# A change to a kernel

A Trainium2 kernel in raw Bass. Each change is traced through the code before it is run; then its result is given, and at the end why.

## The inputs

From the reference program:

~~~python
D_MODEL = 1024
BATCH = 1
SEQ = 512
DEPTH = 1
MEM_LEN = 256
CONV_CH = D_MODEL
CONV_K = 31
DIFF_HEADS = D_MODEL // 128
DIFF_HEAD_DIM = 64
DIFF_V_DIM = 2 * DIFF_HEAD_DIM
DIFF_WIDTH = DIFF_HEADS * DIFF_V_DIM
X_HEADS = 4
X_HEAD_DIM = D_MODEL // X_HEADS
X_WIDTH = X_HEADS * X_HEAD_DIM
N_BRANCH = 3
Q_BLOCK = 128
IN_SIZES = (
    2 * CONV_CH,
    CONV_CH,
    DIFF_WIDTH,
    DIFF_WIDTH,
    DIFF_WIDTH,
    DIFF_WIDTH,
    X_WIDTH,
    X_WIDTH,
    N_BRANCH * D_MODEL,
)
IN_COLS = sum(IN_SIZES)
IN_SPLITS = tuple(int(c) for c in np.cumsum(IN_SIZES)[:-1])
MIX_A = D_MODEL // 2
MIX_B = D_MODEL - MIX_A
CHUNK = 128
A_GROUPS = 4
A_GROUP_DIM = MIX_A // A_GROUPS
B_HEAD_DIM = 64
B_HEADS = MIX_B // B_HEAD_DIM
LORA_W = 64
LORA_A = 64
LORA_G = 160
RWKV_COLS = 3 * MIX_B + LORA_W + LORA_A + LORA_G
IN_COLS_2 = 2 * MIX_A + RWKV_COLS
FFN_HIDDEN = ((8 * D_MODEL + 3 * 256 - 1) // (3 * 256)) * 256
ALPHA = (2 * DEPTH) ** 0.25
LN_EPS = 1e-5
def setup_inputs(seed=0):
    out = dict(first_inputs(seed))
    for name, value in second_inputs(seed + 1).items():
        if name != "x":
            out[name + "_2"] = value
    return out
def setup_inputs(seed=0):
    import zlib
    import numpy as np
    out = dict(_drawn_inputs(seed))
    spreads = {}
    factors = {'mem_norm_g': 8.0,
     'conv_dw_b': 7.106,
     'conv_ln_g': 5.176,
     'conv_ln_b': 31.511,
     'diff_qn_g': 4.538,
     'diff_kn_g': 4.833,
     'lambda_q1': 3.237,
     'lambda_q2': 200.0,
     'diff_subln_g': 4.407,
     'x_qn_g': 8.0,
     'x_kn_g': 8.0,
     'emb_ln_b_2': 2.793,
     'b_ada_2': 4.839,
     'sg_ln_g_2': 29.589,
     'sg_ln_b_2': 64.0,
     'b_s_2': 7.138,
     'w_up_2': 8.0,
     'a0_2': 8.0,
     'a_up_2': 3.065,
     'k_k_2': 182.474,
     'k_a_2': 8.0,
     'r_k_2': 3.428,
     'lnx_g_2': 28.423,
     'lnx_b_2': 64.0,
     'ln1_b_2': 2.82,
     'ln2_b_2': 2.905}
    for name, (base, spread) in spreads.items():
        noise = np.random.default_rng([zlib.crc32(name.encode()), seed]).standard_normal(out[name].shape)
        drawn = base * np.exp(spread * noise) if base else spread * noise
        out[name] = __import__('jax').numpy.asarray(drawn.astype(out[name].dtype))
    for name, factor in factors.items():
        out[name] = (out[name] * factor).astype(out[name].dtype)
    return out
~~~

## The kernel

This version passes the check below. Parts that the changes do not touch are left out, as marked.

~~~python
import math
import numpy as np
import concourse.bass as bass
from concourse import mybir
FP32 = mybir.dt.float32
FP32R = mybir.dt.float32r
ACT = mybir.ActivationFunctionType
ALU = mybir.AluOpType
AX = mybir.AxisListType.X
P = 128
D = 1024
S = 512
M = 256
KT = D // P
TT = S // P
MT = M // P
# ... lines 17 to 25 left out
FFN = ((8 * D + 3 * 256 - 1) // (3 * 256)) * 256
FT = FFN // P
# ... lines 28 to 30 left out
UNIT = 1024
# ... lines 32 to 34 left out
RAW, SPLIT = 4, 3
LEAD = {1: 5, 2: 6}
# ... lines 37 to 61 left out
        for pair in range(KT // 2):
# ... lines 63 to 81 left out
    for half in range(2):
# ... lines 83 to 102 left out
    for half in range(2):
# ... lines 104 to 109 left out
    for half in range(2):
# ... lines 111 to 121 left out
TILES = {"xv": MT, "dv": TT, "w_out": TT, "pv": TT, "w_out_2": TT, "ffn_out": TT}
class Signal:
    def __init__(self, sem, step=1):
        self.sem, self.step, self.count, self.value, self.counting = sem, step, 0, {}, True
    def up(self, *key):
        self.count += self.step
        if self.counting:
            assert key not in self.value, key
            self.value[key] = self.count
        assert self.value[key] == self.count, key
        return self.sem, self.step
    def at(self, *key):
        return self.sem, self.value.get(key, 1) if self.counting else self.value[key]
    def again(self):
        self.count, self.counting = 0, False
class Chain:
    def __init__(self, sem):
        self.sem, self.count = sem, 0
    def up(self):
        self.count += 1
        return self.sem, 1
    def last(self):
        return self.sem, self.count
    def again(self):
        self.count = 0
# ... lines 147 to 149 left out
    def take(self, engine, signal, *key):
        if self.free is not None:
            engine.wait_ge(*self.free[0].at(*self.free[1]))
        self.free = (signal, key)
        return self.ap
# ... lines 155 to 157 left out
    def take(self, engine, use, signal, *key):
        place = self.places[self.uses % len(self.places)]
        self.uses += 1
        assert self.of.get(use, place.ap) is place.ap, use
        self.of[use] = place.ap
        return place.take(engine, signal, *key)
# ... lines 164 to 174 left out
        self.nc, self.at, self.end = nc, at, end
# ... lines 176 to 184 left out
def view(t):
    return t.bitcast(FP32)
# ... lines 187 to 192 left out
def build(nc, dram, out):
    plan = unit_plan()
    index = {entry[0]: n for n, entry in enumerate(plan)}
    weights_of = [n for n, entry in enumerate(plan) if entry[2] != "A"]
    turn_of = {u: n for n, u in enumerate(weights_of)}
# ... lines 198 to 210 left out
    parts = [usable.pair(f"weight{n}", [P, UNIT]) for n in range(SPLIT)]
    scratch = [usable(f"scratch{n}", [P, S]) for n in range(8)]
    ident = usable("ident", [P, P])
# ... lines 214 to 219 left out
    fold = usable("fold", [P, 4, KT])
# ... lines 221 to 231 left out
    h_T = here.pair("h_T", [P, KT, S])
# ... lines 233 to 246 left out
    mem_T = here.pair("mem_T", [P, KT, M])
# ... lines 248 to 256 left out
    x_in = [here(f"x_in{t}", [P, D]) for t in range(TT)]
    here = Map(nc, vx_at, END)
    mem_in = [here(f"mem_in{t}", [P, D]) for t in range(MT)]
    here = Map(nc, cross_at, END)
    distance = here("distance", [P, S])
    bias = [here(f"bias{n}", [P, S]) for n in range(2)]
# ... lines 263 to 272 left out
    x_rows = [second(f"x_rows{t}", [P, D]) for t in range(TT)]
# ... lines 274 to 290 left out
    h2_T = here.pair("h2_T", [P, KT, S])
# ... lines 292 to 306 left out
    h3_T = here.pair("h3_T", [P, KT, S])
    here = Map(nc, const_at, END)
    hidden = [here.pair(f"hidden{n}", [P, S]) for n in range(11)]
# ... lines 310 to 320 left out
    units, stats, side = bank_ring((0, 1, 2)), bank_ring((3,)), bank_ring((4, 5, 6, 7))
# ... lines 322 to 325 left out
    half_places, last_places = bank_ring((0, 1, 2, 3)), bank_ring(range(8))
    places = [Place(t[:, :]) for t in (*scratch, *more)]
    def place_ring(numbers, extra=()):
        rings.append(Ring([places[n] for n in numbers] + [Place(t[:, :]) for t in extra]))
        return rings[-1]
    conv_gate_ring, sq_ring, conv_r_ring = place_ring((0, 1)), place_ring((2, 3, 4)), place_ring((5,))
    silu_ring, norm_ring, norm_ring_q = place_ring((6, 7, 10)), place_ring((8, 9, 0, 1)), place_ring((8, 9))
# ... lines 333 to 339 stand in the diff
    change_ring = place_ring((), scratch[7:8])
    final_ring = place_ring((), (scratch[7], *scratch[0:4]))
    f_logw, f_a, f_sq, f_wall, s_sq, f_total, f_kk = scratch[0:7]
    gate_tiles = {2: scratch[0:2], 5: scratch[5:7]}
    def column(name, n=0):
        at = COLUMN_AT[name] + n
        return columns[:, at:at + 1]
# ... lines 347 to 355 left out
    EPS6, EPS5, EPSG, SHIFT = eps[:, 0:1], eps[:, 1:2], eps[:, 2:3], eps[:, 3:4]
    class Mix:
        def __init__(self, part):
            self.part = part
        def __getitem__(self, key):
            lanes, k, tokens = key
            return y_a[self.part][lanes, k, tokens] if k < FW else y_b[lanes, k - FW, self.part, tokens]
    def head_rows(m):
        return slice((m % 2) * HALF, (m % 2 + 1) * HALF)
    def cut(n, size=P):
        return slice(n * size, (n + 1) * size)
# ... lines 367 to 372 left out
    act_own = chain("act_own")
# ... lines 374 to 378 left out
    product = signal("product")
# ... lines 380 to 389 left out
    turned, turned_hi, turned_lo = signal("turned"), signal("turned_hi"), signal("turned_lo")
# ... lines 391 to 405 left out
    row_ready, row_stat, row_root = signal("row_ready"), signal("row_stat"), signal("row_root")
# ... lines 407 to 416 left out
    hidden_hi, hidden_lo = signal("ffn_hi"), signal("ffn_lo")
    moved = signal("residual_moved")
# ... lines 419 to 421 left out
        progress.update(hi=0, lo=0)
        table[0] = None
    def mm3(pe, o, lhs, rhs, start, stop):
        pe.matmul(o, lhs[0], rhs[0], start=start, stop=False)
        pe.matmul(o, lhs[0], rhs[1], start=False, stop=False)
        return pe.matmul(o, lhs[1], rhs[0], start=False, stop=stop)
    def activate(act, o, i, func, bias=0.0, scale=1.0, accum=None):
        if func in (ACT.Exp, ACT.Ln) and table[0] != LN_EXP:
            act.preload_act_table_set(LN_EXP)
            table[0] = LN_EXP
        elif func not in (ACT.Exp, ACT.Ln, ACT.Copy, ACT.Square, ACT.Identity):
            table[0] = func
        if accum is None:
            return act.activation(o, i, func, bias=bias, scale=scale)
        return act.activation(o, i, func, bias=bias, scale=scale, accum_out=accum)
# ... lines 437 to 439 left out
    def given_back(u):
        label = plan[u][0]
        if label[0] in TILES and label[0] != "ffn_out" and label[-1] == KT // 2 - 1:
            return product.at(*label[:-1], "tile", TILES[label[0]] - 1)
        return product.at(*label)
    def feed_hi(act, count=1):
        for _ in range(count):
            n = progress["hi"]
            if n == len(weights_of):
                return
            progress["hi"] += 1
            u = weights_of[n]
            act.wait_ge(*raw_loaded[u % RAW].at(u))
            if n >= SPLIT:
                act.wait_ge(*given_back(weights_of[n - SPLIT]))
            act.activation(parts[n % SPLIT][0][:, :], raw[u % RAW][:, :], ACT.Copy).then_inc(*weight_hi.up(u))
    def lo_ready(u):
        return weight_lo_pool.at(u) if u in by_pool else weight_lo.at(u)
    def split_lo(engine, u, ready):
        hi, lo = parts[turn_of[u] % SPLIT]
        engine.wait_ge(*weight_hi.at(u))
        engine.tensor_tensor(lo[:, :], raw[u % RAW][:, :], view(hi[:, :]), ALU.subtract).then_inc(*ready.up(u))
    def feed_lo(dve, count=1):
        for _ in range(count):
            while progress["lo"] < len(plan):
                u = progress["lo"]
                progress["lo"] += 1
                slot = raw[u % RAW][:, :]
                if plan[u][2] == "A":
                    _, v, k = plan[u][0]
                    dve.wait_ge(*raw_loaded[u % RAW].at(u))
                    if v == 0 and k == 0:
                        dve.wait_ge(*silu_row_ready.at())
                    dve.scalar_tensor_tensor(out=slot, in0=slot, scalar=1.0, in1=silu_row[:, :], op0=ALU.mult, op1=ALU.mult,
                                             accum_out=mod[:, v, k:k + 1]).then_inc(*ada_done.up(u))
                    continue
                if u not in by_pool:
                    split_lo(dve, u, weight_lo)
                break
# ... lines 479 to 540 left out
        for half in range(2):
# ... lines 542 to 590 left out
    def feature_unit(pe, label, bank, rhs, width=S, mid=None, ready=None):
        u = index[label]
        hi, lo = parts[turn_of[u] % SPLIT]
        pe.wait_ge(*lo_ready(u))
        for k in range(KT):
            if ready:
                pe.wait_ge(*ready(k))
            done = mm3(pe, bank[:, 0:width], (hi[:, cut(k)], lo[:, cut(k)]), (rhs[0][:, k, 0:width], rhs[1][:, k, 0:width]),
                       k == 0, k == KT - 1)
            if k == KT // 2 - 1 and mid:
                mid()
        done.then_inc(*product.up(*label))
    def token_unit(pe, label, pair, out_banks, lhs, bank_of):
        u = index[(*label, pair)]
        hi, lo = parts[turn_of[u] % SPLIT]
        tiles, last = TILES[label[0]], pair == KT // 2 - 1
        pe.wait_ge(*lo_ready(u))
        for t in range(tiles):
            if pair == 0:
                out_banks.append(bank_of(t))
            for j in range(2):
                k = 2 * pair + j
                done = mm3(pe, out_banks[t], (lhs[0][:, k, cut(t)], lhs[1][:, k, cut(t)]),
                           (hi[:, cut(j, 512)], lo[:, cut(j, 512)]), k == 0, k == KT - 1)
            if last:
# ... lines 616 to 646 stand in the diff
        pe_keys(pe)
        for d in range(KT):
            feature_unit(pe, ("proj", 0, d), unit_bank(pe, ("proj", 0, d)), branch,
                         ready=(lambda k: branch_lo.at("conv", k)) if d == 0 else None)
# ... lines 651 to 658 left out
        bank = stats.take(pe, "mean", conv_centred, KT - 1) if n == 0 else stats["mean"]
        pe.wait_ge(*conv_done.at(n))
        done = pe.matmul(bank, ones_all[:, :], conv[:, n, :], start=n == 0, stop=n == KT - 1)
# ... lines 662 to 664 left out
        bank = stats.take(pe, "conv_sq", conv_r) if n == 0 else stats["conv_sq"]
        pe.wait_ge(*conv_sq.at(n))
        pe.matmul(bank, ones_all[:, :], sq_ring["conv", n], start=n == 0, stop=n == KT - 1).then_inc(*conv_summed.up(n))
    def pe_keys(pe):
        def key_sum(h):
            bank = (key_sums if h < 2 else stats).take(pe, ("k_sum", h), norm_r, "xk", h)
            for c in range(2):
# ... lines 672 to 678 stand in the diff
            if i == 2:
                key_sum(0)
                pe_conv_mean(pe, KT - 1)
# ... lines 682 to 686 left out
        for half in range(2):
            out_banks = []
# ... lines 689 to 693 left out
        bank = side.take(pe, ("xs", h, t), expd, "x", h, t)
# ... lines 695 to 701 left out
        bank = side.take(pe, ("xt", h, t), p_lo, "x", h, t)
# ... lines 703 to 707 left out
        bank = side.take(pe, ("xo", h, c), o_gated, "x", h, c)
# ... lines 709 to 715 left out
    def pe_cross(pe):
# ... lines 717 to 749 left out
        for step in range(KT + LEAD[1]):
            if step >= LEAD[1]:
                label = ("proj", 1, step - LEAD[1])
                feature_unit(pe, label, unit_bank(pe, label), branch,
                             ready=(lambda k: branch_lo.at("cross", k)) if step == LEAD[1] else None)
            if step < KT:
                label = ("merge", 1, step)
# ... lines 757 to 775 left out
        bank = side.take(pe, ("dt", h, t), p_lo, "d", h, t)
# ... lines 777 to 781 left out
        bank = side.take(pe, ("do", h), o_normed, h)
# ... lines 783 to 790 left out
        bank = stats.take(pe, ("do", h), o_r, h)
# ... lines 792 to 794 left out
        bank = stats.take(pe, (what, h), norm_r, what, h)
        pe.wait_ge(*norm_sq.at(what, h))
        pe.matmul(bank, ones_head[:, :], norm_ring_d[what, h], start=True, stop=True).then_inc(*norm_sum.up(what, h))
    def pe_differential(pe):
# ... lines 799 to 821 left out
        for h in range(HEADS):
# ... lines 823 to 826 left out
            if h in DV_AT:
                half = DV_AT[h]
                out_banks = []
# ... lines 830 to 843 left out
        for step in range(KT + LEAD[2]):
            if step >= LEAD[2]:
                label = ("proj", 2, step - LEAD[2])
                feature_unit(pe, label, unit_bank(pe, label), branch,
                             ready=(lambda k: branch_lo.at("diff", k)) if step == LEAD[2] else None)
            if step < KT:
                label = ("merge", 2, step)
                feature_unit(pe, label, unit_bank(pe, label), h_T, mid=middle.get(step))
# ... lines 852 to 858 left out
                pe_diff_turn(pe, h - 1, 3)
    def pe_first_out(pe):
# ... lines 861 to 875 stand in the diff
        for n in range(15):
            feature_unit(pe, ("rwkv", n), unit_bank(pe, ("rwkv", n)), h2_T)
            if n in (2, 4, 6, 8):
                t = n // 2 - 1
                bank = side.take(pe, ("sg", t), sg_out, t)
# ... lines 881 to 883 left out
                for g in range(4):
                    done = mm3(pe, bank[:, cut(g)], (v_sg[0][:, cut(g)], v_sg[1][:, cut(g)]),
# ... lines 886 to 889 left out
        bank = wide.take(pe, ("w", f), act_f, f, "log_w")
        pe.matmul(bank, lora_w[0:HALF, cols], lora_in[0:HALF, :], start=True, stop=True).then_inc(*pe_f.up(f, "w"))
        bank = wide.take(pe, ("a", f), act_f, f, "a")
        pe.matmul(bank, lora_w[HALF:P, cols], lora_in[HALF:P, :], start=True, stop=True).then_inc(*pe_f.up(f, "a"))
        yield
        bank = stats.take(pe, ("kk", f), dve_f, f, "clamped")
# ... lines 896 to 900 left out
        bank = stats.take(pe, ("bonus", f), dve_f, f, "bonus")
# ... lines 902 to 915 left out
    def pe_half(pe, f, half):
# ... lines 917 to 920 left out
        tiles = [2 * half, 2 * half + 1]
# ... lines 922 to 931 left out
        bank = wide.take(pe, ("NT", f, half), dve_c, f, half, "N")
# ... lines 933 to 958 left out
        bank = wide.take(pe, ("LkV", f, half), act_c, f, half, "LkV")
# ... lines 960 to 964 left out
        bank = wide.take(pe, ("GH", f, half), act_c, f, half, "GH")
# ... lines 966 to 1002 left out
        bank = wide.take(pe, ("later", f), dve_s, f, "later")
# ... lines 1004 to 1008 left out
        bank = wide.take(pe, ("mean", f), dve_s, f, "centred")
# ... lines 1010 to 1012 left out
        bank = wide.take(pe, ("var", f), act_s, f, "r")
# ... lines 1014 to 1016 left out
        bank = wide.take(pe, ("gate", f), dve_s, f, "y")
# ... lines 1018 to 1037 left out
    def pe_gate_rows(pe, v):
        for half in range(2):
            bank = units.take(pe, ("gate", v, half), gate_row, v, half)
            pe.wait_ge(*diagonal.at(v, half))
            pe.matmul(bank, ones_all[:, :], gate_tiles[v][half][:, :], start=True, stop=True).then_inc(*gate_sum.up(v, half))
    def pe_second_out(pe):
        pe_gate_rows(pe, 2)
        pe.wait_ge(*ya_lo.at(TT - 1))
        pe.wait_ge(*yb_lo.at(FW - 1))
# ... lines 1047 to 1076 stand in the diff
        activate(act, o, log, ACT.Exp, scale=-0.5).then_inc(*got)
    def act_square_rows(act, what, t, source, loaded):
        act.wait_ge(*loaded.at())
# ... lines 1080 to 1089 stand in the diff
    def act_norm_root(act, what, h, bank, o, size, width=S):
        act.wait_ge(*norm_sum.at(what, h))
        act_root(act, o[:, 0:width], bank[:, 0:width], o[:, 0:width], 1.0 / size, EPS6, norm_r.up(what, h))
    def act_branch_hi(act, name, n, source, step):
        act.wait_ge(*step)
        act.activation(branch[0][:, n, :], source, ACT.Copy).then_inc(*branch_hi.up(name, n))
    def act_program(act):
# ... lines 1097 to 1106 stand in the diff
            feed_hi(act)
            act_take(act, ("conv_gate", n), conv_gates[:, n, :], ACT.Silu)
            feed_hi(act)
# ... lines 1110 to 1112 left out
            feed_hi(act)
            if n == 0:
                for t in range(MT):
                    act_square_rows(act, "mem", t, mem_in[t], mem_loaded[t])
                act.wait_ge(*c_loaded.at())
# ... lines 1118 to 1124 stand in the diff
        act_cross(act)
        act_differential(act)
        act_first_out(act)
# ... lines 1128 to 1131 left out
    def act_conv_out(act, n):
        act.wait_ge(*conv_tapped.at(n))
        act.activation(conv[:, n, :], conv_places["conv", n], ACT.Copy).then_inc(*conv_done.up(n))
    def act_keys(act):
        def squares(h):
            for c in range(2):
                o = norm_ring.take(act, ("xk", h, c), norm_lo, "xk", h, c)
                act.wait_ge(*product.at("xk", 2 * h + c))
                act.activation(o[:, 0:M], key_places["xk", 2 * h + c][:, 0:M], ACT.Square).then_inc(*norm_sq.up("xk", h, c))
# ... lines 1141 to 1189 left out
        for half in range(2):
# ... lines 1191 to 1194 left out
    def act_cross(act):
# ... lines 1196 to 1251 left out
        for step in range(KT + LEAD[1]):
# ... lines 1253 to 1257 left out
            if step < KT:
                feed_hi(act)
                label = ("merge", 1, step)
# ... lines 1261 to 1270 left out
    def act_differential(act):
# ... lines 1272 to 1349 left out
        for step in range(KT + LEAD[2]):
# ... lines 1351 to 1366 left out
            if step < KT:
                feed_hi(act)
                label = ("merge", 2, step)
# ... lines 1370 to 1382 left out
            if step == KT:
                act.wait_ge(*product.at("merge", 2, KT - 1))
            for d in Y_AT_STEP.get(step, ()):
                act_y_hi(act, d)
    def act_y_hi(act, d):
        act.wait_ge(*y_added.at(2, d))
# ... lines 1389 to 1412 stand in the diff
            feed_hi(act)
            act_take(act, ("pu", n), u_T[:, n, :], ACT.Gelu_apprx_tanh)
        feed_hi(act, KT // 2)
        for t in range(TT):
            v = sg_ring.take(act, t, sg_lo, t)
            act.wait_ge(*product.at("pv", 0, "tile", t))
            activate(act, v, side["pv", t], ACT.Gelu_apprx_tanh).then_inc(*sg_gelu.up(t))
        for n in range(15):
            feed_hi(act)
            o = shifted_ring.take(act, n, shift_done, n)
            act.wait_ge(*product.at("rwkv", n))
            act.activation(o[:, 1:1 + S], units["rwkv", n], ACT.Copy).then_inc(*taken["act"].up("rwkv", n))
            if n in (0, 2, 4, 6):
# ... lines 1426 to 1430 left out
                act.activation(v_sg[0][:, :], sg_ring[t], ACT.Copy).then_inc(*sg_hi.up(t))
# ... lines 1432 to 1498 left out
    def act_states(act, f):
# ... lines 1500 to 1511 left out
        act.activation(y_b[:, f, 0, :], k_T[:, f, :], ACT.Copy).then_inc(*yb_hi.up(f))
# ... lines 1513 to 1519 left out
    def act_gate_rows(act, v):
        for half in range(2):
            act.wait_ge(*gate_sum.at(v, half))
# ... lines 1523 to 1534 stand in the diff
            act_take(act, ("ffn_g", n), gate, ACT.Silu)
# ... lines 1536 to 1542 stand in the diff
    def mult(dve, o, a, b):
        return dve.tensor_tensor(o, a, b, ALU.mult)
    def fused(dve, o, a, scalar, b, op0, op1):
        return dve.scalar_tensor_tensor(out=o, in0=a, scalar=scalar, in1=b, op0=op0, op1=op1)
# ... lines 1547 to 1556 stand in the diff
    def dve_branch_lo(dve, name, n, source):
        dve_rest(dve, branch[1][:, n, :], source, branch[0][:, n, :], branch_hi.at(name, n)).then_inc(*branch_lo.up(name, n))
    def dve_row_stat(dve, what, t, source, pieces):
        found = spot(ROW_SPOT[what], t, "stats", n=6 * pieces)
        for n in range(pieces):
            dve.bn_stats(found[:, 6 * n:6 * n + 6], source[:, cut(n, 512)]).then_inc(*dve_own.up())
        dve.wait_ge(*dve_own.last())
        dve.bn_aggr(spot(ROW_SPOT[what], t, "mv", n=2), found).then_inc(*row_stat.up(what, t))
    def dve_row_norm(dve, what, t, source, got):
        dve.wait_ge(*row_root.at(what, t))
        dve.tensor_scalar(source, source, spot(ROW_SPOT[what], t, "mv", n=2)[:, 0:1], spot(ROW_SPOT[what], t, "r"), ALU.subtract,
                          ALU.mult).then_inc(*got)
    def dve_program(dve):
# ... lines 1570 to 1578 stand in the diff
            dve.wait_ge(*product.at("conv_a", n))
            mult(dve, u_pad[n % 2][:, PAD:PAD + S], units["conv_a", n], conv_gate_ring[n]).then_inc(*taken["dve"].up("conv_a", n))
            if n == 1:
                for t in range(MT):
                    dve_root_rows(dve, "mem", t, mem_in[t])
            dve_taps(dve, n)
        dve_keys(dve)
        for d in range(KT):
            feed_lo(dve)
            dve.wait_ge(*taken["act"].at("merge", 0, d))
            dve.wait_ge(*product.at("proj", 0, d))
# ... lines 1590 to 1596 left out
        dve_ffn(dve)
    def dve_taps(dve, n):
        def weight(j):
# ... lines 1600 to 1606 stand in the diff
        for j in range(1, CONV_K):
            dve.wait_ge(*dve_own.last())
            done = fused(dve, o, u[:, j:j + S], weight(j), o, ALU.mult, ALU.add)
            done.then_inc(*(dve_own.up() if j < CONV_K - 1 else conv_tapped.up(n)))
            if j in (7, 15, 23):
# ... lines 1612 to 1618 stand in the diff
                dve.wait_ge(*conv_mean.at())
            fused(dve, conv[:, n, :], stats["mean"], -1.0 / D, conv[:, n, :], ALU.mult, ALU.add).then_inc(*conv_centred.up(n))
        def key_full(h):
            dve.wait_ge(*norm_r.at("xk", h))
            for c in (1, 0):
                fused(dve, norm_ring["xk", h, c][:, 0:M], key_places["xk", 2 * h + c][:, 0:M], column("x_kn_g", c),
                      norm_ring["xk", h, 0][:, 0:M], ALU.mult, ALU.mult).then_inc(*taken["dve"].up("xk", 2 * h + c))
# ... lines 1626 to 1663 left out
        for half in range(2):
# ... lines 1665 to 1885 left out
    def dve_fold(dve):
        dve.wait_ge(*ada_done.at(index["ada", 5, KT - 1]))
# ... lines 1888 to 1890 left out
        dve.wait_ge(*dve_own.last())
        for n, (gain, shift, shift_v) in enumerate((("emb_ln_g_2", "emb_ln_b_2", 0), ("ln1_g_2", "ln1_b_2", 3))):
            fused(dve, fold[:, 2 * n, :], mod[:, shift_v + 1, :], 1.0, vector_columns(gain), ALU.add, ALU.mult).then_inc(
                *dve_own.up())
            fused(dve, fold[:, 2 * n + 1, :], mod[:, shift_v + 1, :], 1.0, vector_columns(shift), ALU.add, ALU.mult).then_inc(
                *dve_own.up())
        dve.wait_ge(*dve_own.last())
        dve.tensor_tensor(fold[:, 1, :], fold[:, 1, :], mod[:, 0, :], ALU.add).then_inc(*dve_own.up())
        dve.tensor_tensor(fold[:, 3, :], fold[:, 3, :], mod[:, 3, :], ALU.add).then_inc(*fold_ready.up())
    def dve_first_out(dve):
        dve_y_lo(dve, KT - 1)
        dve_fold(dve)
        def residual(t, half):
            if half == 0:
                dve.wait_ge(*again_loaded[t].at())
            dve.wait_ge(*product.at("w_out", half, "tile", t))
# ... lines 1907 to 1934 stand in the diff
            feed_lo(dve)
            for half in range(2):
                dve_gain_rows(dve, "emb", n, half, rows).then_inc(*moved.up("emb", n, half))
        feed_lo(dve, KT // 2)
        for n in range(15):
            feed_lo(dve)
            p, change = shifted_ring[n], change_ring.take(dve, n, shift_done, n)
            dve.wait_ge(*taken["act"].at("rwkv", n))
            dve.tensor_tensor(change, p[:, 0:S], p[:, 1:1 + S], ALU.subtract).then_inc(*dve_own.up())
# ... lines 1944 to 1947 left out
            dve.wait_ge(*dve_own.last())
            fused(dve, target, change, column("mu_shift_2", n), p[:, 1:1 + S], ALU.mult, ALU.add).then_inc(*shift_done.up(n))
# ... lines 1950 to 1982 left out
        dve.tensor_tensor(f_logw[:, :], f_total[:, :], f_logw[:, :], ALU.subtract).then_inc(*dve_f.up(f, "before"))
# ... lines 1984 to 2025 left out
    def dve_half(dve, f, half):
        LM, X, Y, W = work[half]
        P_T, Z = chunk_state[f % 2]
        tiles = [2 * half, 2 * half + 1]
# ... lines 2030 to 2112 left out
    def dve_diagonals(dve, v):
        for half in range(2):
            for n in range(4):
                k = 4 * half + n
                done = dve.tensor_scalar(gate_tiles[v][half][:, cut(n)], ident[:, :], mod[:, v, k:k + 1], None, ALU.mult)
                if n == 3:
                    done.then_inc(*diagonal.up(v, half))
    def dve_residual(dve, what, t, half, bank, gate, o):
        mult(dve, o, bank, gate[:, :]).then_inc(*moved.up(what, t, half))
        dve.wait_ge(*moved.at(what, t, half))
        rows_half = x_rows[t][:, cut(half, 512)]
        return fused(dve, rows_half, rows_half, ALPHA, o, ALU.mult, ALU.add)
    def dve_second_out(dve):
        def residual(t, half):
            dve.wait_ge(*gate_row.at(2, half))
            dve.wait_ge(*product.at("w_out_2", half, "tile", t))
# ... lines 2129 to 2148 stand in the diff
            if n:
                dve_hidden_lo(dve, n - 1)
            feed_lo(dve)
# ... lines 2152 to 2162 stand in the diff
                dve.wait_ge(*gate_row.at(5, half))
                dve.wait_ge(*product.at("ffn_out", FT - 1, "tile", t, half))
                o = final_ring.take(dve, ("ffn", t, half), row_ready, "x3", t, half)
                dve_residual(dve, "ffn", t, half, last_places["ffn", t, half], gate_tiles[5][half], o).then_inc(
                    *row_ready.up("x3", t, half))
            dve.wait_ge(*row_ready.at("x3", t, 1))
            dve_row_stat(dve, "ln2", t, x_rows[t], 2)
# ... lines 2170 to 2172 left out
    def dve_hidden_lo(dve, n):
        dve_rest(dve, hidden[n][1][:, :], act_ring["ffn", n], hidden[n][0][:, :], hidden_hi.at(n)).then_inc(*hidden_lo.up(n))
    def dve_last_rows(dve, t):
        dve_row_norm(dve, "ln2", t, x_rows[t][:, :], row_ready.up("ln2", t))
        dve.wait_ge(*row_ready.at("ln2", t))
        dve.wait_ge(*rows_loaded.at("ln2", 1, 1))
        for half in range(2):
            dve_gain_rows(dve, "ln2", t, half, ln_rows).then_inc(*row_ready.up("ln2", t, half))
# ... lines 2181 to 2243 left out
        at = COLUMN_AT[name]
# ... lines 2245 to 2272 left out
~~~

## The check

Each version is built for the chip and then run in the instruction-level simulator with its race detector on. The run must end, and the outputs must be finite and agree with the reference within bounds. A version can fail by a data race, a semaphore race, a deadlock, NaN or inf, wrong values, a read of memory that it has not written, or a refusal by the build. The simulator fills memory that was never written with NaN and refuses most reads of bytes that still belong to an earlier tile.

## Change 1, to the kernel above

~~~diff
--- before.py
+++ after.py
@@ -333,7 +333,7 @@
     x_gate_ring, p_ring, merge_ring = place_ring((0, 1, 2, 3)), place_ring((4, 5, 6, 7)), place_ring((8, 9, 10, 0, 1))
     norm_ring_d, d_gate_ring, o_ring = place_ring((0, 1)), place_ring((2, 3)), place_ring((4,))
     last_merge_ring = place_ring((0, 1), late_gates)
-    act_ring = place_ring((0, 1, 2, 3))
+    act_ring, modulated_ring = place_ring((0, 1, 2, 3)), place_ring((2, 3, 4))
     sg_ring, shifted_ring = place_ring((0, 1, 2, 3)), place_ring((), shifted)
     s_ring = place_ring((), (*scratch[5:8], *more))
     s_out_ring, product_ring = place_ring((), scratch[5:7]), place_ring((), scratch[5:8])
@@ -616,31 +616,57 @@
                 done.then_inc(*product.up(*label, "tile", t))
         if not last:
             done.then_inc(*product.up(*label, pair))
+    def token_rows(pe, label, out_banks, lhs, turn):
+        last = KT // 2 - 1
+        for t in range(TT):
+            for pair in range(1, last + 1):
+                if t == 0:
+                    pe.wait_ge(*lo_ready(index[(*label, pair)]))
+                hi, lo = parts[turn_of[index[(*label, pair)]] % SPLIT]
+                for j in range(2):
+                    k = 2 * pair + j
+                    done = mm3(pe, out_banks[t], (lhs[0][:, k, cut(t)], lhs[1][:, k, cut(t)]),
+                               (hi[:, cut(j, 512)], lo[:, cut(j, 512)]), False, k == KT - 1)
+                if pair == last:
+                    done.then_inc(*product.up(*label, "tile", t))
+                elif t == TT - 1:
+                    done.then_inc(*product.up(*label, pair))
+            if t == 2:
+                turn()
     def unit_bank(pe, label):
         return units.take(pe, label, taken[TAKEN_BY[label[0]]], *label)
-    def pe_turn_rows(pe, what, tiles, count):
-        for k in range(KT):
-            pe_turn_rows_at(pe, what, tiles, count, k)
     def turn_places(what):
         return mem_places if what == "mem" else side
-    def pe_turn_rows_at(pe, what, tiles, count, k):
-        bank = turn_places(what).take(pe, (what, k), turned_lo, what, k)
-        for t in range(count):
-            if k == 0:
-                pe.wait_ge(*row_ready.at(what, t))
-            done = pe.transpose(bank[:, cut(t)], tiles[t][:, cut(k)], ident[:, :])
-        done.then_inc(*turned.up(what, k))
+    def turned_last(what, k):
+        return k if what in ("x", "mem") else k | 1
+    def turned_bank(what, g, k):
+        return turn_places(what)[what, g, turned_last(what, k)][:, cut(k % 2, M)]
+    def turned_columns(g):
+        return cut(g, M)
+    def pe_turn_pair(pe, what, tiles, g, pair):
+        for k in (2 * pair, 2 * pair + 1):
+            if k == 2 * pair or turned_last(what, k - 1) != k:
+                last = turned_last(what, k)
+                turn_places(what).take(pe, (what, g, last), turned_lo, what, g, last)
+            for n in range(2):
+                if k == 0:
+                    pe.wait_ge(*row_ready.at(what, 2 * g + n))
+                done = pe.transpose(turned_bank(what, g, k)[:, cut(n)], tiles[2 * g + n][:, cut(k)], ident[:, :])
+            done.then_inc(*turned.up(what, g, k))
+    def pe_turn_group(pe, what, tiles, g):
+        for pair in range(KT // 2):
+            pe_turn_pair(pe, what, tiles, g, pair)
     def pe_program(pe):
         pe.wait_ge(*consts.at())
-        pe_turn_rows(pe, "x", x_in, TT)
-        pe.wait_ge(*turned_lo.at("x", KT - 1))
+        pe_turn_group(pe, "x", x_in, 0)
+        pe_turn_group(pe, "x", x_in, 1)
         for n in range(KT):
-            feature_unit(pe, ("conv_b", n), unit_bank(pe, ("conv_b", n)), h_T)
+            feature_unit(pe, ("conv_b", n), unit_bank(pe, ("conv_b", n)), h_T,
+                         ready=(lambda k: turned_lo.at("x", 1, k)) if n == 0 else None)
             feature_unit(pe, ("conv_a", n), unit_bank(pe, ("conv_a", n)), h_T)
             feature_unit(pe, ("conv_gate", n), unit_bank(pe, ("conv_gate", n)), h_T)
             if 2 <= n < 6:
-                for k in (2 * n - 4, 2 * n - 3):
-                    pe_turn_rows_at(pe, "mem", mem_in, MT, k)
+                pe_turn_pair(pe, "mem", mem_in, 0, n - 2)
             feature_unit(pe, ("merge", 0, n), unit_bank(pe, ("merge", 0, n)), h_T)
             if n:
                 pe_conv_mean(pe, n - 1)
@@ -672,7 +698,7 @@
                 pe.wait_ge(*norm_sq.at("xk", h, c))
                 done = pe.matmul(bank[:, 0:M], ones_all[:, :], norm_ring["xk", h, c][:, 0:M], start=c == 0, stop=c == 1)
             done.then_inc(*norm_sum.up("xk", h))
-        pe.wait_ge(*turned_lo.at("mem", KT - 1))
+        pe.wait_ge(*turned_lo.at("mem", 0, KT - 1))
         for i in range(KT):
             bank = key_places.take(pe, ("xk", i), taken["dve"], "xk", i)
             feature_unit(pe, ("xk", i), bank, mem_T, M)
@@ -861,15 +887,16 @@
         for half in range(2):
             places = side if half == 0 else half_places
             out_banks = []
-            for pair in range(KT // 2):
+            for pair in range(KT // 2) if half == 0 else (0,):
                 if half == 0:
                     pe.wait_ge(*y_lo.at(2 * pair + 1))
                 token_unit(pe, ("w_out", half), pair, out_banks, h_T, lambda t: places.take(pe, ("w_out", half, t), row_ready, "x1", t, half))
+        token_rows(pe, ("w_out", 1), out_banks, h_T, lambda: pe_turn_group(pe, "emb", x_rows, 0))
     def pe_second_in(pe):
-        pe_turn_rows(pe, "emb", x_rows, TT)
-        pe.wait_ge(*turned_lo.at("emb", KT - 1))
+        pe_turn_group(pe, "emb", x_rows, 1)
         for n in range(4):
-            feature_unit(pe, ("pu", n), unit_bank(pe, ("pu", n)), h2_T)
+            feature_unit(pe, ("pu", n), unit_bank(pe, ("pu", n)), h2_T,
+                         ready=(lambda k: turned_lo.at("emb", 1, k)) if n == 0 else None)
         out_banks = []
         for pair in range(KT // 2):
             token_unit(pe, ("pv", 0), pair, out_banks, h2_T, lambda t: side.take(pe, ("pv", t), sg_gelu, t))
@@ -1047,30 +1074,40 @@
         for half in range(2):
             places = side if half == 0 else half_places
             out_banks = []
-            for pair in range(KT // 2):
+            for pair in range(KT // 2) if half == 0 else (0,):
                 token_unit(pe, ("w_out_2", half), pair, out_banks, (Mix(0), Mix(1)), lambda t: places.take(pe, ("w_out_2", half, t), moved, "mix", t, half))
+        token_rows(pe, ("w_out_2", 1), out_banks, (Mix(0), Mix(1)), lambda: pe_turn_group(pe, "ln1", x_rows, 0))
     def pe_ffn(pe):
-        pe_turn_rows(pe, "ln1", x_rows, TT)
-        pe.wait_ge(*turned_lo.at("ln1", KT - 1))
+        pe_turn_group(pe, "ln1", x_rows, 1)
         for n in range(FT):
-            feature_unit(pe, ("ffn_g", n), unit_bank(pe, ("ffn_g", n)), h3_T)
+            if n == 10:
+                pe_gate_rows(pe, 5)
+            feature_unit(pe, ("ffn_g", n), unit_bank(pe, ("ffn_g", n)), h3_T,
+                         ready=(lambda k: turned_lo.at("ln1", 1, k)) if n == 0 else None)
             feature_unit(pe, ("ffn_u", n), unit_bank(pe, ("ffn_u", n)), h3_T)
-        pe_gate_rows(pe, 5)
-        out_banks = {(t, half): last_places.take(pe, ("ffn", t, half), moved, "ffn", t, half)
-                     for t in range(TT) for half in range(2)}
-        for n in range(FT):
+        out_banks = {}
+        for n in range(FT - SPLIT):
             u = index["ffn_out", n]
             hi, lo = parts[turn_of[u] % SPLIT]
             pe.wait_ge(*lo_ready(u))
             pe.wait_ge(*hidden_lo.at(n))
             for t in range(TT):
                 for half in range(2):
+                    if n == 0:
+                        out_banks[t, half] = last_places.take(pe, ("ffn", t, half), moved, "ffn", t, half)
                     done = mm3(pe, out_banks[t, half], (hidden[n][0][:, cut(t)], hidden[n][1][:, cut(t)]),
-                               (hi[:, cut(half, 512)], lo[:, cut(half, 512)]), n == 0, n == FT - 1)
-                    if n == FT - 1:
-                        done.then_inc(*product.up("ffn_out", n, "tile", t, half))
-            if n < FT - 1:
-                done.then_inc(*product.up("ffn_out", n))
+                               (hi[:, cut(half, 512)], lo[:, cut(half, 512)]), n == 0, False)
+            done.then_inc(*product.up("ffn_out", n))
+        for t in range(TT):
+            for half in range(2):
+                for n in range(FT - SPLIT, FT):
+                    if t == 0 and half == 0:
+                        pe.wait_ge(*lo_ready(index["ffn_out", n]))
+                        pe.wait_ge(*hidden_lo.at(n))
+                    hi, lo = parts[turn_of[index["ffn_out", n]] % SPLIT]
+                    done = mm3(pe, out_banks[t, half], (hidden[n][0][:, cut(t)], hidden[n][1][:, cut(t)]),
+                               (hi[:, cut(half, 512)], lo[:, cut(half, 512)]), False, n == FT - 1)
+                done.then_inc(*product.up("ffn_out", FT - 1, "tile", t, half))
     def act_root(act, o, i, log, scale, bias, got):
         activate(act, log, i, ACT.Ln, bias=bias, scale=scale).then_inc(*act_own.up())
         act.wait_ge(*act_own.last())
@@ -1080,10 +1117,10 @@
         activate(act, junk[:, :], source[:, :], ACT.Square, accum=spot(what, "sq", t)).then_inc(*act_own.up())
         act.wait_ge(*act_own.last())
         act_root(act, spot(what, "r", t), spot(what, "sq", t), spot(what, "ln", t), 1.0 / D, EPS6, rooted.up(what, t))
-    def act_turned(act, what, hi, gain, k, width):
-        act.wait_ge(*turned.at(what, k))
-        activate(act, hi[:, k, 0:width], turn_places(what)[what, k][:, 0:width], ACT.Copy, scale=column(gain, k)).then_inc(
-            *turned_hi.up(what, k))
+    def act_turned(act, what, hi, gain, g, k):
+        act.wait_ge(*turned.at(what, g, turned_last(what, k)))
+        activate(act, hi[:, k, turned_columns(g)], turned_bank(what, g, k), ACT.Copy, scale=column(gain, k)).then_inc(
+            *turned_hi.up(what, g, k))
     def act_take(act, label, o, func):
         act.wait_ge(*product.at(*label))
         activate(act, o, units[label], func).then_inc(*taken["act"].up(*label))
@@ -1097,10 +1134,12 @@
         act.wait_ge(*consts.at())
         for t in range(TT):
             act_square_rows(act, "x", t, x_in[t], x_loaded[t])
-        feed_hi(act, SPLIT)
         act.wait_ge(*columns_loaded.at())
-        for k in range(KT):
-            act_turned(act, "x", h_T[0], "norm_g", k, S)
+        for g in range(2):
+            for k in range(KT):
+                act_turned(act, "x", h_T[0], "norm_g", g, k)
+                if k == KT - 1 or g and k == KT // 2:
+                    feed_hi(act)
         for n in range(KT):
             feed_hi(act)
             act_take(act, ("conv_b", n), conv_gate_ring.take(act, n, taken["dve"], "conv_a", n), ACT.Sigmoid)
@@ -1118,7 +1157,7 @@
                 activate(act, silu_row[:, :], silu_row[:, :], ACT.Silu).then_inc(*silu_row_ready.up())
             if 2 <= n < 6:
                 for k in (2 * n - 4, 2 * n - 3):
-                    act_turned(act, "mem", mem_T[0], "mem_norm_g", k, M)
+                    act_turned(act, "mem", mem_T[0], "mem_norm_g", 0, k)
         act_conv_out(act, KT - 1)
         act_keys(act)
         feed_hi(act, KT)
@@ -1389,24 +1428,34 @@
         act.activation(h_T[0][:, d, :], y_T[:, d, :], ACT.Copy).then_inc(*y_hi.up(d))
     def act_first_out(act):
         act_y_hi(act, KT - 1)
-        feed_hi(act, KT)
+        feed_hi(act, KT - SPLIT)
     def act_row_root(act, what, t, eps_column):
         act.wait_ge(*row_stat.at(what, t))
         act_root(act, spot(ROW_SPOT[what], t, "r"), spot(ROW_SPOT[what], t, "mv", n=2)[:, 1:2], spot(ROW_SPOT[what], t, "ln"), 1.0, eps_column,
                  row_root.up(what, t))
-    def act_modulated(act, what, hi, n, k):
-        full = act_ring.take(act, (what, k), turned_lo, what, k)
-        act.wait_ge(*turned.at(what, k))
-        activate(act, full, side[what, k], ACT.Identity, bias=fold[:, 2 * n + 1, k:k + 1], scale=fold[:, 2 * n, k:k + 1]).then_inc(
-            *act_own.up())
+    def act_modulated(act, what, hi, n, g, k):
+        full = modulated_ring.take(act, (what, g, k), turned_lo, what, g, k)[:, 0:M]
+        act.wait_ge(*turned.at(what, g, turned_last(what, k)))
+        activate(act, full, turned_bank(what, g, k), ACT.Identity, bias=fold[:, 2 * n + 1, k:k + 1],
+                 scale=fold[:, 2 * n, k:k + 1]).then_inc(*act_own.up())
         act.wait_ge(*act_own.last())
-        act.activation(hi[:, k, :], full, ACT.Copy).then_inc(*turned_hi.up(what, k))
+        act.activation(hi[:, k, turned_columns(g)], full, ACT.Copy).then_inc(*turned_hi.up(what, g, k))
+    def act_rows(act, what, hi, n):
+        for t in range(TT):
+            act_row_root(act, what, t, EPS5)
+            if t == 2:
+                for k in range(6):
+                    act_modulated(act, what, hi, n, 0, k)
+        for k in range(6, KT):
+            act_modulated(act, what, hi, n, 0, k)
+        feed_hi(act)
+        for k in range(KT):
+            act_modulated(act, what, hi, n, 1, k)
+            if k in (KT // 2, KT - 1):
+                feed_hi(act)
     def act_second_in(act):
-        for t in range(TT):
-            act_row_root(act, "emb", t, EPS5)
         act.wait_ge(*fold_ready.at())
-        for k in range(KT):
-            act_modulated(act, "emb", h2_T[0], 0, k)
+        act_rows(act, "emb", h2_T[0], 0)
         act.wait_ge(*ws_kept.at())
         act.activation(w_sp[0][:, :], w_s[:, :], ACT.Copy).then_inc(*wsp_hi.up())
         for n in range(4):
@@ -1523,12 +1572,9 @@
             act.activation(gate_tiles[v][half][:, :], units["gate", v, half], ACT.Copy).then_inc(*gate_row.up(v, half))
     def act_second_out(act):
         act_gate_rows(act, 2)
-        feed_hi(act, KT)
+        feed_hi(act, KT - SPLIT)
     def act_ffn(act):
-        for t in range(TT):
-            act_row_root(act, "ln1", t, EPS5)
-        for k in range(KT):
-            act_modulated(act, "ln1", h3_T[0], 1, k)
+        act_rows(act, "ln1", h3_T[0], 1)
         for n in range(FT):
             feed_hi(act)
             gate = act_ring.take(act, ("ffn", n), hidden_lo, n)
@@ -1536,7 +1582,8 @@
             feed_hi(act)
             act.wait_ge(*taken["dve"].at("ffn_u", n))
             act.activation(hidden[n][0][:, :], gate, ACT.Copy).then_inc(*hidden_hi.up(n))
-        act_gate_rows(act, 5)
+            if n == 9:
+                act_gate_rows(act, 5)
         feed_hi(act, FT)
         for t in range(TT):
             act_row_root(act, "ln2", t, EPS5)
@@ -1547,10 +1594,10 @@
     def dve_rest(dve, o, full, hi, step):
         dve.wait_ge(*step)
         return dve.tensor_tensor(o, full, view(hi), ALU.subtract)
-    def dve_turned(dve, what, pair, gain, k, width):
-        dve.wait_ge(*turned_hi.at(what, k))
-        fused(dve, pair[1][:, k, 0:width], turn_places(what)[what, k][:, 0:width], column(gain, k), view(pair[0][:, k, 0:width]), ALU.mult,
-              ALU.subtract).then_inc(*turned_lo.up(what, k))
+    def dve_turned(dve, what, pair, gain, g, k):
+        dve.wait_ge(*turned_hi.at(what, g, k))
+        fused(dve, pair[1][:, k, turned_columns(g)], turned_bank(what, g, k), column(gain, k),
+              view(pair[0][:, k, turned_columns(g)]), ALU.mult, ALU.subtract).then_inc(*turned_lo.up(what, g, k))
     def dve_root_rows(dve, what, t, source):
         dve.wait_ge(*rooted.at(what, t))
         dve.tensor_scalar(source[:, :], source[:, :], spot(what, "r", t), None, ALU.mult).then_inc(*row_ready.up(what, t))
@@ -1570,9 +1617,11 @@
         dve.wait_ge(*columns_loaded.at())
         for t in range(TT):
             dve_root_rows(dve, "x", t, x_in[t])
-        feed_lo(dve, SPLIT)
-        for k in range(KT):
-            dve_turned(dve, "x", h_T, "norm_g", k, S)
+        for g in range(2):
+            for k in range(KT):
+                dve_turned(dve, "x", h_T, "norm_g", g, k)
+                if k == KT - 1 or g and k == KT // 2:
+                    feed_lo(dve)
         for n in range(KT):
             feed_lo(dve)
             dve.wait_ge(*taken["act"].at("conv_b", n))
@@ -1600,7 +1649,7 @@
             return column("conv_dw", j * KT + n)
         u = u_pad[n % 2]
         if n == 0:
-            dve.wait_ge(*turned_lo.at("x", KT - 1))
+            dve.wait_ge(*turned_lo.at("x", 1, KT - 1))
         o = conv_places.take(dve, ("conv", n), conv_done, n)
         dve.wait_ge(*taken["dve"].at("conv_a", n))
         dve.tensor_scalar(o, u[:, 0:S], weight(0), column("conv_dw_b", n), ALU.mult, ALU.add).then_inc(*dve_own.up())
@@ -1612,7 +1661,7 @@
                 feed_lo(dve)
             if j == 24 and 2 <= n < 6:
                 for k in (2 * n - 4, 2 * n - 3):
-                    dve_turned(dve, "mem", mem_T, "mem_norm_g", k, M)
+                    dve_turned(dve, "mem", mem_T, "mem_norm_g", 0, k)
     def dve_keys(dve):
         def centre(n):
             if n == 0:
@@ -1907,28 +1956,36 @@
             bank = side["w_out", 0, t] if half == 0 else half_places["w_out", 1, t]
             rows_half = x_rows[t][:, cut(half, 512)]
             dve.tensor_tensor(rows_half, rows_half, bank, ALU.add).then_inc(*row_ready.up("x1", t, half))
+            return row_ready.at("x1", t, half)
         feed_lo(dve, 4)
         for t in range(TT):
             residual(t, 0)
-        feed_lo(dve, 4)
+        feed_lo(dve, KT // 2 - SPLIT)
+        dve_rows(dve, "emb", h2_T, lambda t: residual(t, 1))
+    def dve_modulated(dve, what, pair, g, k):
+        dve_rest(dve, pair[1][:, k, turned_columns(g)], modulated_ring[what, g, k][:, 0:M], pair[0][:, k, turned_columns(g)],
+                 turned_hi.at(what, g, k)).then_inc(*turned_lo.up(what, g, k))
+    def dve_rows(dve, what, pair, residual):
         for t in range(TT):
-            residual(t, 1)
-            dve.wait_ge(*row_ready.at("x1", t, 1))
-            dve_row_stat(dve, "emb", t, x_rows[t], 2)
-            if t:
-                dve_row_norm(dve, "emb", t - 1, x_rows[t - 1][:, :], row_ready.up("emb", t - 1))
-        dve_row_norm(dve, "emb", TT - 1, x_rows[TT - 1][:, :], row_ready.up("emb", TT - 1))
-    def dve_modulated(dve, what, pair, k):
-        dve_rest(dve, pair[1][:, k, :], act_ring[what, k], pair[0][:, k, :], turned_hi.at(what, k)).then_inc(
-            *turned_lo.up(what, k))
+            dve.wait_ge(*residual(t))
+            dve_row_stat(dve, what, t, x_rows[t], 2)
+            dve_row_norm(dve, what, t, x_rows[t][:, :], row_ready.up(what, t))
+            if t == 2:
+                for k in range(KT // 2):
+                    dve_modulated(dve, what, pair, 0, k)
+        for k in range(KT // 2, KT):
+            dve_modulated(dve, what, pair, 0, k)
+        feed_lo(dve)
+        for k in range(KT):
+            dve_modulated(dve, what, pair, 1, k)
+            if k in (KT // 2, KT - 1):
+                feed_lo(dve)
     def dve_gain_rows(dve, what, t, half, gains):
         rows_half = x_rows[t][:, cut(half, 512)]
         mult(dve, rows_half, rows_half, gains[half][:, :]).then_inc(*dve_own.up())
         dve.wait_ge(*dve_own.last())
         return dve.tensor_tensor(rows_half, rows_half, gains[2 + half][:, :], ALU.add)
     def dve_second_in(dve):
-        for k in range(KT):
-            dve_modulated(dve, "emb", h2_T, k)
         dve_rest(dve, w_sp[1][:, :], w_s[:, :], w_sp[0][:, :], wsp_hi.at()).then_inc(*wsp_lo.up())
         dve.wait_ge(*rows_loaded.at("emb", 1, 1))
         for n in range(4):
@@ -2129,20 +2186,13 @@
             bank = side["w_out_2", 0, t] if half == 0 else half_places["w_out_2", 1, t]
             o = product_ring.take(dve, ("mix", t, half), row_ready, "x2", t, half)
             dve_residual(dve, "mix", t, half, bank, gate_tiles[2][half], o).then_inc(*row_ready.up("x2", t, half))
+            return row_ready.at("x2", t, half)
         feed_lo(dve, 4)
         for t in range(TT):
             residual(t, 0)
-        feed_lo(dve, 4)
-        for t in range(TT):
-            residual(t, 1)
-            dve.wait_ge(*row_ready.at("x2", t, 1))
-            dve_row_stat(dve, "ln1", t, x_rows[t], 2)
-            if t:
-                dve_row_norm(dve, "ln1", t - 1, x_rows[t - 1][:, :], row_ready.up("ln1", t - 1))
-        dve_row_norm(dve, "ln1", TT - 1, x_rows[TT - 1][:, :], row_ready.up("ln1", TT - 1))
+        feed_lo(dve, KT // 2 - SPLIT)
+        dve_rows(dve, "ln1", h3_T, lambda t: residual(t, 1))
     def dve_ffn(dve):
-        for k in range(KT):
-            dve_modulated(dve, "ln1", h3_T, k)
         dve.wait_ge(*rows_loaded.at("ln1", 1, 1))
         for n in range(FT):
             feed_lo(dve)
@@ -2152,11 +2202,12 @@
             dve.wait_ge(*taken["act"].at("ffn_g", n))
             dve.wait_ge(*product.at("ffn_u", n))
             mult(dve, act_ring["ffn", n], units["ffn_u", n], act_ring["ffn", n]).then_inc(*taken["dve"].up("ffn_u", n))
+            if n == 8:
+                dve_diagonals(dve, 5)
             if 2 <= n < 6:
                 for half in range(2):
                     dve_gain_rows(dve, "ln1", n - 2, half, ln_rows).then_inc(*moved.up("ln1", n - 2, half))
         dve_hidden_lo(dve, FT - 1)
-        dve_diagonals(dve, 5)
         feed_lo(dve, FT)
         for t in range(TT):
             for half in range(2):
~~~

### Trace

1. Inventory, in diff order.
- Rings: `act_ring` stays on places 0-3; new `modulated_ring` on 2, 3, 4.
- `token_rows`: new; pairs 1-3 of half 1 run row by row, with `turn()` after t=2.
- Transposes: two-tile groups `g`, keys `(what, g, k)`, 256 columns each; "emb"/"ln1" put two k in one bank, "x"/"mem" one.
- `pe_program`: two x groups; `ready` on the first `conv_b`; mem by pairs.
- `pe_keys`: new key. `w_out`, `w_out_2` half 1: pair 0, then `token_rows`; group 0 is turned inside.
- `pe_ffn`: gate rows at n=10; `ffn_out` runs n=0..18, then bank by bank for 19..21.
- ACT: `act_turned`, `act_modulated`, `act_rows`, feeds of `KT - SPLIT`, gate rows after n=9.
- DVE: the same keys, `dve_rows`, feeds of `KT // 2 - SPLIT`, diagonals at n=8.

2. Do `modulated_ring` and `act_ring` lose track of each other on places 2 and 3? `place_ring` builds from the same `places[n]` objects, and `Place.take` waits on `self.free` of the object. `("ffn", 2)` on place 2 therefore waits for the last ln1 `turned_lo` there. The keys match: ACT takes `(what, g, k)` and DVE reads `modulated_ring[what, g, k]`. Closed.

3. What raw uses of scratch cross this? `gate_tiles[2]` is scratch[0:2], and DVE reads it in `residual(3, 1)` while ln1 group 0 is modulated. Modulation writes 2, 3 and 4; `product_ring` is 5, 6, 7. The three sets are disjoint. `act_ring` first writes scratch[0] after `product.at("ffn_g", 0)`, which follows `turned_lo.at("ln1", 1, 7)`, hence after every residual.

4. `token_rows` flags. Pair 0 goes through `token_unit`: k=0 has start True, and `out_banks` fills with banks 0-3. Then t=0 runs pairs 1, 2, 3 (k=2..7) with start False and stop at k=7. One bank holds one group. The transposes in between go to `side`, banks 4-7. By the PSUM page's rule, `first_mm` clears bits only in its own bank, so t=3's partial sum in bank 3 survives the turn.

5. Weight parts. Number the eight `w_out` units 0..7. Pairs 1-3 of half 1 are 5, 6, 7, one in each of the three parts. Unit 5 needs 2 back, 6 needs 3 (`"tile", 3` of half 0), and 7 needs 4, which `token_unit` signals as `product.up(*label, 0)`. None needs another of the three. Their return is at t=3: `product.up(*label, 1)`, `(…, 2)`, then tile 3, the names `given_back` asks for. With three units ahead, ACT feeds 3..7 in five calls and three more in `act_rows`, 8 as before. DVE: 4+1+3 = 8. At the start, feeds fall at (g0,k7), (g1,k4), (g1,k7): three, as before.

6. Is there a cycle around `turn`? PE has signalled tiles 0-2, then waits for `row_ready("emb", 0)` and `("emb", 1)`. DVE does residual, stat and norm for t=0 and 1; norm waits for `row_root`, which ACT issues before any modulation. Group 0 takes four side banks freed by `row_ready("x1", t, 0)`, signalled earlier. No cycle there.

7. Three modulated places against ACT's six and DVE's four. ACT does k=0..5 after root 2: k=3 needs low 0, k=4 low 1, k=5 low 2. DVE issues low 0..3 after norm 2, before residual 3. ACT then does root 3, and k=6 needs low 3, already issued; k=7 needs low 4, which comes after norm 3. DVE norm 3 waits for root 3, which waits for lows 0-2 and stat 3. Stat 3 needs tile 3's product, which PE issues after its four-bank turn. It runs through.

8. Group 1. PE's first take waits for `turned_lo("emb", 0, 1)`; k=0 waits for rows 2 and 3. ACT k=0 is use 8, on the place of use 5. ACT's first feed, between groups, needs the return of unit 5 at t=3, already after the turn. DVE's feed after k=4 waits for a high part ACT issues after its own k=4. For ln1 the order is identical, with `moved("mix", t, 0)` freeing side banks.

9. Bank conflict in paired banks? k=0 writes columns 0:256 and k=1 256:512 of one bank. ACT waits for `turned.at(what, g, k | 1)`, so PE is finished there. DVE's `dve_modulated` reads SBUF only. For "x", DVE does read PSUM, but `turned_last` gives each k its own bank, and DVE waits for `turned_hi` of that k. A reused bank waits for `turned_lo` of its last k. No two engines share a bank.

10. Shapes: `turned_columns(0)` is 0:256, fitting `mem_T` width 256; g=1 gives 256:512 of h_T. In `turned_bank`, odd mem k uses columns 256:512; the ring's line is left out, but `key_places` slices `[:, 0:M]`, and the builder of banks serves 512 elsewhere.

11. Readers of h_T: the first `conv_b` waits at each k for `turned_lo("x", 1, k)`, later on DVE than all of group 0. Later units follow on PE. `pu` and `ffn_g` do likewise.

12. `x_rows` reuse: `dve_gain_rows` writes row n only after `dve_rows` ends, whose last low piece follows all transposes. `dve_row_norm` right after the stat waits for `row_root`; `residual` returns the signal waited on before `bn_stats`.

13. Gate rows 5. DVE writes scratch[5:7] at n=8; the last `product_ring` uses are covered by the `row_ready("x2", t, 1)` waits. PE, after `ffn_u` 9, waits for `diagonal`; ACT after n=9 waits for `gate_sum`. `ffn_u` 10 may take a gate bank and waits for `gate_row`; ACT has nothing blocking before it. No later ffn ring touches 5 or 6: `final_ring` is 7 and 0-3. Closed.

14. `ffn_out`: n=0 takes and starts each of eight banks. Units 19, 20, 21 occupy three parts; unit 21 needs 18 back, signalled by `product.up("ffn_out", 18)`. The keys for 19 and 20 vanish, and no printed wait requests them: `feed_hi` stops at the last weight. DVE reads a bank only after its own `"tile", t, half`, while PE has moved on to another.

15. Early writing of h2_T and h3_T. Group 0 writes h2_T while PE still reads h_T for t=3, and h3_T while `Mix` reads y_a and y_b. Would they share bytes? The offsets (lines 274-306) are left out, so nothing printed shows an overlap. The same holds for DMA waits.

16. Weighing: flags, part returns, ring waits and key names all close, and every feed total agrees. The riskiest new access is the group 0 modulated write during t=3 of the output product; its scratch side is closed by `place_ring((2, 3, 4))` beside scratch[0:2] and [5:8], its banks by `side` against `half_places`. The placement of h2_T and h3_T remains the residual doubt. The forecast is a pass.

Verdict before the run: it passes the check (chance of passing: 77 in 100).

### Result

The version passed the check. It also gave the right result on a Trainium2 chip.

## Why change 1 passed

A near version failed with a data race:

~~~text
PsumBankConflict: PSUM bank conflict (core 0): Activation READ(bank4) and the earlier PE WRITE(bank4) both use PSUM bank 4, partitions 0-31, and nothing orders them: the earlier instruction is PE instruction #4 and engine Activation is only synchronized with PE instructions through #2.
Prior Instruction I-6990 :  PE Matmult out=[dt.float32@bank4_set+384:[[512, 128], [1, 128]]] in=[dt.float32@ident_67_set:[[128, 128], [1, 128]], dt.float32@x_in1_105_set+128:[[1024, 128], [1, 128]]] start_tensor_calc=True stop_tensor_calc=True is_transpose=True tile_size=(128, 128) tile_position=(0, 0)  update:S[turned]++1
[cut]
~~~

From that version to this one (the hunks that bear on the fault; 3 others are left out):

~~~diff
--- before.py
+++ after.py
@@ -638,11 +638,15 @@
     def turn_places(what):
         return mem_places if what == "mem" else side
+    def turned_last(what, k):
+        return k if what in ("x", "mem") else k | 1
     def turned_bank(what, g, k):
-        return turn_places(what)[what, g, k // 2][:, cut(k % 2, M)]
+        return turn_places(what)[what, g, turned_last(what, k)][:, cut(k % 2, M)]
     def turned_columns(g):
         return cut(g, M)
     def pe_turn_pair(pe, what, tiles, g, pair):
-        turn_places(what).take(pe, (what, g, pair), turned_lo, what, g, 2 * pair + 1)
         for k in (2 * pair, 2 * pair + 1):
+            if k == 2 * pair or turned_last(what, k - 1) != k:
+                last = turned_last(what, k)
+                turn_places(what).take(pe, (what, g, last), turned_lo, what, g, last)
             for n in range(2):
                 if k == 0:
@@ -1115,5 +1119,5 @@
         act_root(act, spot(what, "r", t), spot(what, "sq", t), spot(what, "ln", t), 1.0 / D, EPS6, rooted.up(what, t))
     def act_turned(act, what, hi, gain, g, k):
-        act.wait_ge(*turned.at(what, g, k))
+        act.wait_ge(*turned.at(what, g, turned_last(what, k)))
         activate(act, hi[:, k, turned_columns(g)], turned_bank(what, g, k), ACT.Copy, scale=column(gain, k)).then_inc(
             *turned_hi.up(what, g, k))
@@ -1431,6 +1435,6 @@
                  row_root.up(what, t))
     def act_modulated(act, what, hi, n, g, k):
-        full = act_ring.take(act, (what, g, k), turned_lo, what, g, k)[:, 0:M]
-        act.wait_ge(*turned.at(what, g, k))
+        full = modulated_ring.take(act, (what, g, k), turned_lo, what, g, k)[:, 0:M]
+        act.wait_ge(*turned.at(what, g, turned_last(what, k)))
         activate(act, full, turned_bank(what, g, k), ACT.Identity, bias=fold[:, 2 * n + 1, k:k + 1],
                  scale=fold[:, 2 * n, k:k + 1]).then_inc(*act_own.up())
~~~

The easiest place to break is the transpose bank. `pe_turn_pair` lets two k share one bank for "emb" and "ln1", so an ACT read of the first half can meet a PE write of the second. `turned_last` closes this: ACT waits for `turned.at(what, g, turned_last(what, k))`, the odd k. For "x" and "mem" each k takes its own bank. That also parts DVE's PSUM read of one k from ACT's read of the next.

The near version put each pair in one bank and waited only for `turned.at(what, g, k)`. Its message fits x group 0, k = 1, n = 1: offset 256 + 128 = 384 in bank 4, source `x_in1` + 128. The two transposes of k = 0 and the two of k = 1 make that write PE instruction #4, while ACT was synchronized through #2, the end of k = 0. The ACT read is likely that of k = 0; the shown message cuts it off.

The deciding rule is in the PSUM page and the message: two engines on one bank and quadrant need an order, even at disjoint columns. The page says the chip raises `PSUM_COLLISION`. For "emb" and "ln1" DVE reads only SBUF copies, so waiting for the pair suffices. That the old waits would also conflict there was not run.

The trace in hindsight. Step 9 decided it: it separates the paired banks, where ACT waits for the odd k, from the single banks of "x".

Step 13 is false in "ACT has nothing blocking before it": `act.wait_ge(*taken["dve"].at("ffn_u", n))` for n = 9 and the gate's own `gate_sum` wait stand before. Both can be met, since PE issues `ffn_u` 9 before `pe_gate_rows(pe, 5)` and DVE runs `dve_diagonals(dve, 5)` after n = 8.

Step 10 rested on the left-out `mem_places` line and step 15 on the left-out offsets of `h2_T` and `h3_T`. The simulator pass settles both for this checker: no out-of-bounds access or unordered overlap was reported. The chip gave the right result too.

To carry over. When transposes are packed two to a PSUM bank and share its quadrants, check that every reader on another engine is ordered with every write into that bank, not only with those of its own columns (here ACT waits for the last write), and that two engines never read the bank's halves unordered.
